# A change to a kernel

A Trainium2 kernel in Tile. Each change is traced through the code before it is run; then its result is given, and at the end why.

## The inputs

From the reference program:

~~~python
D_MODEL = 1024
BATCH = 1
SEQ = 512
DEPTH = 1
BRANCH_WIDTH = D_MODEL // 2
N_BRANCH = 3
HGRN_KEY = 128
HGRN_VAL = 128
HGRN_HEADS = BRANCH_WIDTH // HGRN_KEY
HGRN_CHUNK = 64
LB_FLOOR = 1e-30
CONV_K = 3
SG_CHUNK = 128
SG_GROUPS = 4
SG_GROUP_DIM = BRANCH_WIDTH // SG_GROUPS
D_FF = 4 * D_MODEL
NORM_EPS = 1e-6
LN_EPS = 1e-5
IN_COLS = 9 * BRANCH_WIDTH + N_BRANCH * D_MODEL
kernel_name = 'hybrid_hgrn2_shortconv_spatialgate_block'
_first_inputs = setup_inputs
_narrow_inputs = setup_inputs
_drawn_inputs = setup_inputs
def setup_inputs(seed: int = 0) -> dict:
    key = jax.random.key(seed)
    ks = jax.random.split(key, 17)
    W, D = BRANCH_WIDTH, D_MODEL
    nrm = jax.random.normal
    f32 = jnp.float32
    return {
        'x': nrm(ks[0], (BATCH, SEQ, D), f32),
        'w_in': nrm(ks[1], (DEPTH, D, IN_COLS), f32) * D ** -0.5,
        'g_mix': 1.0 + 0.01 * nrm(ks[2], (DEPTH, D), f32),
        'lower_bounds': 0.1 * nrm(ks[3], (DEPTH, W), f32),
        'g_hgrn_out': 1.0 + 0.01 * nrm(ks[4], (DEPTH, W), f32),
        'w_conv': nrm(ks[5], (DEPTH, CONV_K, W), f32) * CONV_K ** -0.5,
        'sg_ln_g': 1.0 + 0.01 * nrm(ks[6], (DEPTH, W), f32),
        'sg_ln_b': 0.01 * nrm(ks[7], (DEPTH, W), f32),
        'w_sg': nrm(ks[8], (DEPTH, SG_GROUPS, SG_CHUNK, SG_CHUNK), f32) * SG_CHUNK ** -0.5,
        'b_sg': 1.0 + 0.01 * nrm(ks[9], (DEPTH, SG_GROUPS, SG_CHUNK), f32),
        'w_branch': nrm(ks[10], (DEPTH, N_BRANCH, W, D), f32) * W ** -0.5,
        'w_o': nrm(ks[11], (DEPTH, D, D), f32) * D ** -0.5,
        'g_ffn': 1.0 + 0.01 * nrm(ks[12], (DEPTH, D), f32),
        'w_ff1': nrm(ks[13], (DEPTH, D, D_FF), f32) * D ** -0.5,
        'w_ff2': nrm(ks[14], (DEPTH, D_FF, D), f32) * D_FF ** -0.5,
        'g_final': 1.0 + 0.01 * nrm(ks[15], (D,), f32),
    }
def setup_inputs(seed=0):
    import zlib
    import numpy as np
    out = dict(_first_inputs(seed))
    spreads = {}
    factors = {'g_mix': 14.915,
     'g_hgrn_out': 64.0,
     'sg_ln_g': 64.0,
     'sg_ln_b': 64.0,
     'b_sg': 64.0,
     'g_ffn': 56.992,
     'g_final': 32.634}
    for name, (base, spread) in spreads.items():
        noise = np.random.default_rng([zlib.crc32(name.encode()), seed]).standard_normal(out[name].shape)
        drawn = base * np.exp(spread * noise) if base else spread * noise
        out[name] = __import__('jax').numpy.asarray(drawn.astype(out[name].dtype))
    for name, factor in factors.items():
        out[name] = (out[name] * factor).astype(out[name].dtype)
    return out
def setup_inputs(seed=0):
    out = dict(_narrow_inputs(seed))
    wider = {'g_hgrn_out': 12.0,
     'sg_ln_g': 12.0,
     'sg_ln_b': 12.0,
     'b_sg': 12.0,
     'g_ffn': 6.5,
     'g_final': 6.39}
    for name, times in wider.items():
        mean = out[name].mean()
        out[name] = (mean + times * (out[name] - mean)).astype(out[name].dtype)
    return out
def setup_inputs(seed=0):
    import zlib
    import numpy as np
    out = dict(_drawn_inputs(seed))
    spreads = {}
    factors = {'g_hgrn_out': 35.166, 'sg_ln_g': 2.914, 'sg_ln_b': 2.935}
    for name, (base, spread) in spreads.items():
        noise = np.random.default_rng([zlib.crc32(name.encode()), seed]).standard_normal(out[name].shape)
        drawn = base * np.exp(spread * noise) if base else spread * noise
        out[name] = __import__('jax').numpy.asarray(drawn.astype(out[name].dtype))
    for name, factor in factors.items():
        out[name] = (out[name] * factor).astype(out[name].dtype)
    return out
~~~

## The kernel

This version passes the check below. Lines that stand in the diff are not repeated here, as marked.

~~~python
from contextlib import ExitStack
import concourse.bass as bass
import concourse.tile as tile
from concourse import mybir
from concourse._compat import with_exitstack
F32 = mybir.dt.float32
F32R = mybir.dt.float32r
U8 = mybir.dt.uint8
AF = mybir.ActivationFunctionType
ALU = mybir.AluOpType
P = 128
S = 512
D = 1024
KD = D // P
BW = 512
NH = 4
DFF = 4096
NF = DFF // P
GF = 4
NG = NF // GF
EPS = 1e-6
# ... lines 22 to 27 stand in the diff
@with_exitstack
def trunk_kernel(ctx: ExitStack, tc, xT, w_f, w_t, w_bc, w_a, w_o, w_1, w_2, vecs, rows, w_sg, cst, lmask, out):
    nc = tc.nc
# ... lines 31 to 38 stand in the diff
        uid[0] += 1
        return f"{s}_{uid[0]}"
    def ct(shape, name, dt=F32):
        return cp.tile(shape, dt, name=name, tag=name)
    def xslot(i, dt):
        return rp.tile([P, S], dt, tag=f"x{i}", name=nm("x"))
    def zslot(i, dt):
        return rp.tile([P, S], dt, tag=f"z{i}", name=nm("z"))
    def hslot(i, dt):
# ... lines 48 to 55 stand in the diff
        return e.tensor_tensor(out=o, in0=a, in1=b, op=op)
    def raw():
        return wp.tile([P, 2 * S], F32, tag="raw", name=nm("raw"))
    def split(src, hi, lo):
        act.activation(hi, src, AF.Copy)
        tt(dve, lo, src, f(hi), ALU.subtract)
    def load_w(dram):
        r = raw()
        nc.sync.dma_start(r, dram)
        hi = wp.tile([P, 2 * S], F32R, tag="wh", name=nm("wh"))
        lo = wp.tile([P, 2 * S], F32R, tag="wl", name=nm("wl"))
        split(r, hi, lo)
        return hi, lo
    def mm3(o, lh, ll, rh, rl, start, stop):
        pe.matmul(o, lh, rh, start=start, stop=False)
        pe.matmul(o, lh, rl, start=False, stop=False)
        pe.matmul(o, ll, rh, start=False, stop=stop)
# ... lines 73 to 399 stand in the diff
        hi = xslot(2 * d2, F32R)
        lo = xslot(2 * d2 + 1, F32R)
        act.activation(hi, x2[d2], AF.Copy, scale=g)
        dve.scalar_tensor_tensor(out=lo, in0=x2[d2], scalar=g, in1=f(hi), op0=ALU.mult, op1=ALU.subtract)
        x2h.append(hi)
        x2l.append(lo)
# ... lines 406 to 412 stand in the diff
        ws = [load(i) for i in range(n)]
        accs = [acc() for _ in range(n)]
        for i in range(n):
            for k in range(KD - 1):
                mm3(accs[i], ws[i][0][:, cs(k)], ws[i][1][:, cs(k)], *rhs(k), k == 0, False)
        for i in range(n):
            k = KD - 1
            mm3(accs[i], ws[i][0][:, cs(k)], ws[i][1][:, cs(k)], *rhs(k), False, True)
            done(i, accs[i])
    def full(i, load, rhs, done):
        w = load(i)
        a = acc()
        for k in range(KD):
            mm3(a, w[0][:, cs(k)], w[1][:, cs(k)], *rhs(k), k == 0, k == KD - 1)
        done(i, a)
    ld_o = lambda i: load_w(w_o[i])
    staggered(2, ld_o, lambda k: mg[k], residual)
    for d2 in range(2, KD):
        full(d2, ld_o, lambda k: mg[k], residual)
    rstd2 = ct([P, 4], "rstd2")
    r2b = ct([P, S], "rb2")
# ... lines 434 to 446 stand in the diff
        hi, lo = zslot(s0, F32R), zslot(s0 + 1, F32R)
        split(t, hi, lo)
        hid[i] = (hi, lo)
    ld_1 = lambda i: load_w(w_1[i])
    def load_2(i):
        r = raw()
        nc.sync.dma_start(r, w_2[i])
        s0 = (i % 6) * 2
        hi, lo = hslot(s0, F32R), hslot(s0 + 1, F32R)
        split(r, hi, lo)
        return hi, lo
    def ff1(g):
        i0 = g * GF
        if g == 0:
            staggered(2, ld_1, lambda k: (x2h[k], x2l[k]), ff1_done)
            i0 += 2
        for i in range(i0, (g + 1) * GF):
            full(i, ld_1, lambda k: (x2h[k], x2l[k]), ff1_done)
    def ff2(g):
        w2 = [load_2(g * GF + i) for i in range(GF)]
        for d in range(KD):
            a = acc()
            for i in range(GF):
                hh, hl = hid[g * GF + i]
                mm3(a, w2[i][0][:, cs(d)], w2[i][1][:, cs(d)], hh, hl, i == 0, i == GF - 1)
            tt(dve, x2[d], x2[d], a, ALU.add)
    def ff2_last(g):
        w2 = [load_2(g * GF + i) for i in range(GF)]
# ... lines 475 to 481 stand in the diff
                    hh, hl = hid[g * GF + i]
                    mm3(a[:, :n2], w2[i][0][:, cs(d)], w2[i][1][:, cs(d)], hh[:, tk], hl[:, tk], i == 0, i == GF - 1)
                xv = x2[d][:, tk]
                tt(dve, xv, xv, a[:, :n2], ALU.add)
# ... lines 486 to 500 stand in the diff
                nc.sync.dma_start(out[d, :, tk], xv)
    for g in range(NG):
        ff1(g)
        if g >= 1:
            ff2(g - 1)
    ff2_last(NG - 1)
def _prepare(inp):
    import numpy as np
    a = {n: np.asarray(v) for n, v in inp.items()}
    w_in = a["w_in"][0]
    blk = w_in.reshape(KD, P, 60, P).transpose(2, 1, 0, 3).reshape(60, P, D)
    w_f = np.concatenate([blk[0:8], blk[12:16], blk[16:32], blk[36:]], axis=0)
    tok = w_in.reshape(4, 2, P, 15, BW).transpose(3, 0, 2, 1, 4).reshape(15, 4, P, 2 * BW)
# ... lines 514 to 520 stand in the diff
        return v.reshape(-1, P).T
    conv = a["w_conv"][0].reshape(3, 4, P).transpose(2, 1, 0).reshape(P, 12)
    vecs = np.concatenate([col(a["g_mix"][0]), col(a["lower_bounds"][0]), col(a["g_hgrn_out"][0]), conv,
                           col(a["g_ffn"][0]), col(a["g_final"]), col(a["sg_ln_g"][0]), col(a["sg_ln_b"][0])], axis=1)
    rows = a["b_sg"][0].reshape(1, -1)
    w_sg = a["w_sg"][0].transpose(2, 0, 1).reshape(P, 4 * P)
    i = np.arange(P)
    cst = np.concatenate([np.eye(P), i[:, None] <= i[None, :]], axis=1).astype(np.float32)
    s, t = i[:, None], i[None, :]
    ms = [(s <= t) & (s // 2 == t // 2)]
    for m in (2, 4, 8, 16, 32, 64):
        ms.append((s // (2 * m) == t // (2 * m)) & (s % (2 * m) < m) & (t % (2 * m) >= m))
    lmask = np.concatenate(ms, axis=1).astype(np.float32)
    return dict(xT=a["x"][0].T.reshape(KD, P, S), w_f=w_f, w_t=w_t, w_bc=w_bc, w_a=w_a, w_o=fm(a["w_o"][0], KD),
                w_1=fm(a["w_ff1"][0], NF), w_2=a["w_ff2"][0].reshape(NF, P, D), vecs=vecs, rows=rows, w_sg=w_sg,
                cst=cst, lmask=lmask)
def kernel(**inputs):
    import numpy as np
    import concourse.bacc as bacc
    from concourse.bass_utils import run_bass_kernel_spmd
    nc = bacc.Bacc("TRN2", target_bir_lowering=False, num_devices=1)
    arrays, args = {}, []
    for name, arr in _prepare(inputs).items():
        arr = np.ascontiguousarray(arr)
        arrays[name] = arr
        args.append(nc.dram_tensor(name, arr.shape, mybir.dt.from_np(arr.dtype), kind="ExternalInput").ap())
    args.append(nc.dram_tensor("out", (KD, P, S), F32, kind="ExternalOutput").ap())
    with tile.TileContext(nc) as tc:
        trunk_kernel(tc, *args)
    r = run_bass_kernel_spmd(nc, [arrays], core_ids=[0])
    o = np.asarray(r.results[0]["out"]).reshape(D, S)
    return np.ascontiguousarray(o.T).reshape(1, S, D)
~~~

## The check

Each version is built for the chip and then run in the instruction-level simulator with its race detector on. The run must end, and the outputs must be finite and agree with the reference within bounds. A version can fail by a data race, a semaphore race, a deadlock, NaN or inf, wrong values, a read of memory that it has not written, or a refusal by the build. The simulator fills memory that was never written with NaN and refuses most reads of bytes that still belong to an earlier tile. Tile gives a tile its slot at its first write; tiles of one tag take their slots in the order in which the code first writes them, while other ready work may be reordered; a deadlock over slots is found when the kernel is built.

## Change 1, to the kernel above

~~~diff
--- before.py
+++ after.py
@@ -22,6 +22,7 @@
 LN_EPS = 1e-5
 LB_FLOOR = 1e-30
 LOG_SHIFT = 50
+WARM = 9
 LN2 = 0.6931471805599453
 V_GMIX, V_LB, V_GH, V_CONV, V_GFFN, V_GFIN, V_LG, V_LB2, V_N = 0, 8, 12, 16, 28, 36, 44, 48, 52
 C_ID, C_TRI, C_N = 0, 128, 256
@@ -31,8 +32,7 @@
     cp = ctx.enter_context(tc.tile_pool(name="cp", bufs=1))
     wp = ctx.enter_context(tc.tile_pool(name="wp", bufs=3))
     rp = ctx.enter_context(tc.tile_pool(name="rp", bufs=1))
-    pa = ctx.enter_context(tc.tile_pool(name="pa", bufs=4, space=bass.MemoryType.PSUM))
-    px = ctx.enter_context(tc.tile_pool(name="px", bufs=4, space=bass.MemoryType.PSUM))
+    pa = ctx.enter_context(tc.tile_pool(name="pa", bufs=8, space=bass.MemoryType.PSUM))
     dve, act, pool, pe = nc.vector, nc.scalar, nc.gpsimd, nc.tensor
     uid = [0]
     def nm(s):
@@ -48,8 +48,6 @@
         return rp.tile([P, 2 * S], dt, tag=f"h{i}", name=nm("h"))
     def acc():
         return pa.tile([P, S], F32, tag="acc", name=nm("acc"))
-    def aux():
-        return px.tile([P, S], F32, tag="aux", name=nm("aux"))
     def f(ap):
         return ap.bitcast(F32)
     def tt(e, o, a, b, op):
@@ -73,327 +71,508 @@
     def cs(k, n=P):
         return slice(k * n, (k + 1) * n)
     vec = ct([P, V_N], "vec")
-    nc.gpsimd.dma_start(vec, vecs)
-    ones = ct([P, P], "ones")
-    pool.memset(ones, 1.0)
-    xh, xl = [], []
-    sq_tot = ct([P, S], "sq_tot")
-    wt0 = []
-    for k in range(KD):
-        r = raw()
-        xr, wr = r[:, :S], r[:, S:]
-        nc.sync.dma_start(xr, xT[k])
-        nc.sync.dma_start(wr, w_t[0, k // 2, :, cs(k % 2, S)])
-        hi = xslot(2 * k, F32R)
-        lo = xslot(2 * k + 1, F32R)
-        g = vec[:, V_GMIX + k:V_GMIX + k + 1]
-        act.activation(hi, xr, AF.Copy, scale=g)
-        dve.scalar_tensor_tensor(out=lo, in0=xr, scalar=g, in1=f(hi), op0=ALU.mult, op1=ALU.subtract)
-        wh = wp.tile([P, S], F32R, tag="wh", name=nm("wh"))
-        wl = wp.tile([P, S], F32R, tag="wl", name=nm("wl"))
-        split(wr, wh, wl)
-        wt0.append((wh, wl))
-        if k == 0:
-            act.activation(sq_tot, xr, AF.Square)
-        else:
-            sq = wp.tile([P, S], F32, tag="tmp", name=nm("sq"), bufs=6)
-            act.activation(sq, xr, AF.Square)
-            tt(pool, sq_tot, sq_tot, sq, ALU.add)
-        xh.append(hi)
-        xl.append(lo)
-        if k == 0:
-            a4 = [acc() for _ in range(4)]
-        for t in range(4):
-            mm3(a4[t], hi[:, cs(t)], lo[:, cs(t)], wh, wl, k == 0, k == KD - 1)
     cons = ct([P, C_N], "cons")
-    nc.gpsimd.dma_start(cons, cst)
     ident = cons[:, C_ID:C_ID + P]
     tri = cons[:, C_TRI:C_TRI + P]
     lm = ct([P, 7 * P], "lm", U8)
-    lf = raw()
-    nc.gpsimd.dma_start(lf[:, :7 * P], lmask)
-    dve.tensor_copy(lm, lf[:, :7 * P])
     sgb = ct([P, S], "sgb")
-    nc.gpsimd.dma_start(sgb, rows.to_broadcast([P, S]))
     wsm = ct([P, 4 * P], "wsm")
-    nc.gpsimd.dma_start(wsm, w_sg)
-    lb = vec[:, V_LB:V_LB + 4]
-    s4 = [ct([P, 4], f"s4_{i}") for i in range(6)]
-    tt(dve, s4[0], lb, lb, ALU.subtract)
-    act.activation(s4[0], s4[0], AF.Exp)
-    dve.reciprocal(s4[1], s4[0])
-    tt(dve, s4[0], s4[0], s4[1], ALU.mult)
-    tt(dve, s4[0], s4[0], s4[0], ALU.subtract)
-    lbs = s4[0]
-    cl = s4[1]
-    dve.tensor_scalar(out=cl, in0=lbs, scalar1=LB_FLOOR, scalar2=float(2.0 ** LOG_SHIFT), op0=ALU.max, op1=ALU.mult)
-    act.activation(cl, cl, AF.Ln)
-    dve.tensor_scalar(out=cl, in0=cl, scalar1=-LOG_SHIFT * LN2, scalar2=None, op0=ALU.add)
-    om = s4[2]
-    dve.tensor_scalar(out=om, in0=lbs, scalar1=-1.0, scalar2=1.0, op0=ALU.mult, op1=ALU.add)
-    al = s4[3]
-    act.activation(al, om, AF.Ln)
-    amc = s4[4]
-    tt(dve, amc, al, cl, ALU.subtract)
-    def rsqrt_cols(src_ps, n, inv, eps, name, dst=None):
-        a = wp.tile([P, 4], F32, tag="ra", name=nm("ra"))
-        s = wp.tile([P, 4], F32, tag="rs", name=nm("rs"))
-        r = dst if dst is not None else wp.tile([P, 4], F32, tag="rr", name=nm("rr"))
-        dve.tensor_scalar(out=a[:, :n], in0=src_ps, scalar1=inv, scalar2=eps, op0=ALU.mult, op1=ALU.add)
+    ones = ct([P, P], "ones")
+    one1 = ct([P, 1], "one1")
+    rstd = ct([P, 4], "rstd")
+    rb = ct([P, S], "rb")
+    rb2 = ct([P, S], "rb2")
+    def tmp(w=S):
+        return wp.tile([P, w], F32, tag="tmp", name=nm("tmp"), bufs=6)
+    def rsqrt_cols(src, n, inv, eps, dst):
+        a = wp.tile([P, 4], F32, tag="ra", name=nm("ra"), bufs=4)
+        s = wp.tile([P, 4], F32, tag="rs", name=nm("rs"), bufs=4)
+        r = dst
+        dve.tensor_scalar(out=a[:, :n], in0=src, scalar1=inv, scalar2=eps, op0=ALU.mult, op1=ALU.add)
         act.activation(s[:, :n], a[:, :n], AF.Sqrt)
         dve.reciprocal(r[:, :n], s[:, :n])
         tt(dve, s[:, :n], r[:, :n], r[:, :n], ALU.mult)
         tt(dve, s[:, :n], s[:, :n], a[:, :n], ALU.mult)
         dve.tensor_scalar(out=s[:, :n], in0=s[:, :n], scalar1=-0.5, scalar2=1.5, op0=ALU.mult, op1=ALU.add)
         tt(dve, r[:, :n], r[:, :n], s[:, :n], ALU.mult)
-        return r
+    def col4():
+        return wp.tile([P, 4], F32, tag="rr", name=nm("rr"), bufs=6)
     def col_sums(ps, src, n=4):
         for t in range(n):
             pe.matmul(ps[:, t:t + 1], src[:, cs(t)], ones[:, 0:1], start=True, stop=True)
-    def bcast(ps, cols, n=4):
-        dg = wp.tile([P, S], F32, tag="tmp", name=nm("dg"), bufs=6)
+    def diag(cols, n=4):
+        dg = tmp()
         for t in range(n):
             dve.tensor_scalar(out=dg[:, cs(t)], in0=ident, scalar1=cols[:, t:t + 1], scalar2=None, op0=ALU.mult)
+        return dg
+    def spread(ps, dg, n=4):
         for t in range(n):
             pe.matmul(ps[:, cs(t)], ones, dg[:, cs(t)], start=True, stop=True)
-    rstd = ct([P, 4], "rstd")
-    cps = aux()
-    col_sums(cps, sq_tot)
-    rsqrt_cols(cps[:, :4], 4, 1.0 / D, EPS, "r1", rstd)
-    rb = ct([P, S], "rb")
-    rb2 = ct([P, S], "rb2")
-    bps = aux()
-    bcast(bps, rstd)
-    act.activation(rb, bps, AF.Copy)
-    tt(pool, rb2, rb, rb, ALU.mult)
-    iv = ct([P, 4, BW], "iv")
-    for t in range(4):
-        act.activation(iv[:, t, :], a4[t], AF.Copy, scale=rstd[:, t:t + 1])
-    def proj(dram):
-        wh, wl = load_w(dram)
-        a = acc()
-        for k in range(KD):
-            mm3(a, wh[:, cs(k)], wl[:, cs(k)], xh[k], xl[k], k == 0, k == KD - 1)
-        return a
-    zt = [[(zslot((n * 4 + c) * 2, F32R), zslot((n * 4 + c) * 2 + 1, F32R)) for c in range(4)] for n in range(3)]
-    def lmk(i):
-        return lm[:, cs(i)].unsqueeze(1).to_broadcast([P, 4, P])
     def v4(ap):
         return ap.rearrange("p (b s) -> p b s", b=4)
-    def hgrn(h):
-        hs = [hslot((h % 2) * 6 + i, F32) for i in range(6)]
-        fp, t1, y, kk, qs, sg, A, go, QB, a256, a128, att = [hs[i // 2][:, cs(i % 2, S)] for i in range(12)]
-        a = proj(w_f[4 + h])
+    def vcol(i):
+        return vec[:, i:i + 1]
+    xh, xl = [], []
+    kk = [None] * NH
+    A = [None] * NH
+    iv = []
+    vln = []
+    heads = []
+    zt = [[None] * 4 for _ in range(3)]
+    part = {}
+    mg = []
+    s4 = [ct([P, 4], f"s4_{i}") for i in range(5)]
+    lbs, cl, om, al, amc = s4
+    units = []
+    pre, post = {}, {}
+    def at(table, slot, fn, *a):
+        table.setdefault(slot, []).append((fn, a))
+    def unit(src, mm, ev=None, n=2 * S):
+        units.append((src, n, mm, ev))
+        return len(units) - 1
+    def proj(j, ev):
+        def mm(w):
+            a = acc()
+            for k in range(KD):
+                mm3(a, w[0][:, cs(k)], w[1][:, cs(k)], xh[k], xl[k], k == 0, k == KD - 1)
+            return a
+        return unit(w_f[j], mm, ev)
+    def ev_f(h, a):
+        kk[h] = zslot(2 * h, F32)
+        A[h] = zslot(2 * h + 1, F32)
+        hs = [hslot(h * 4 + i, F32) for i in range(4)]
+        names = ("QA", "t1", "QB", "y", "q", "R", "go", "att")
+        d = {n: hs[i // 2][:, cs(i % 2, S)] for i, n in enumerate(names)}
+        heads.append(d)
+        fp = d["QA"]
         tt(dve, fp, a, rb, ALU.mult)
-        act.activation(t1, fp, AF.Abs)
-        act.activation(t1, t1, AF.Exp, scale=-1.0)
-        act.activation(t1, t1, AF.Ln, bias=1.0)
-        dve.scalar_tensor_tensor(out=y, in0=fp, scalar=0.0, in1=t1, op0=ALU.min, op1=ALU.subtract)
-        act.activation(kk, fp, AF.Sigmoid, scale=-1.0)
-        pool.tensor_scalar(out=kk, in0=kk, scalar1=om[:, h:h + 1], scalar2=0.0, op0=ALU.mult, op1=ALU.add)
-        act.activation(t1, y, AF.Abs, bias=amc[:, h:h + 1])
-        act.activation(t1, t1, AF.Exp, scale=-1.0)
-        act.activation(t1, t1, AF.Ln, bias=1.0)
-        dve.tensor_scalar(out=y, in0=y, scalar1=al[:, h:h + 1], scalar2=cl[:, h:h + 1], op0=ALU.add, op1=ALU.max)
-        tt(dve, A, y, t1, ALU.add)
-        a = proj(w_f[h])
-        tt(dve, qs, a, rb, ALU.mult)
-        act.activation(sg, qs, AF.Sigmoid)
-        tt(pool, qs, qs, sg, ALU.mult)
-        a = proj(w_f[8 + h])
-        tt(dve, go, a, rb, ALU.mult)
-        act.activation(go, go, AF.Sigmoid)
-        return dict(h=h, k=kk, q=qs, A=A, R=sg, go=go, QA=fp, QB=QB, a256=a256, a128=a128[:, :256], att=att, t1=t1, y=y)
-    def hgrn_mix(d):
-        h, kk, qs, A, R = d["h"], d["k"], d["q"], d["A"], d["R"]
-        att = d["att"]
-        pool.memset(att, 0.0)
-        def halves(ap, m):
-            v = ap.rearrange("p (b two m) -> p b two m", two=2, m=m)
-            return v[:, :, 0, :], v[:, :, 1, :]
-        def level_ps(lh, rh, mi):
-            ps = aux()
+        act.activation(kk[h], fp, AF.Sigmoid, scale=-1.0)
+        act.activation(d["t1"], fp, AF.Abs)
+        pool.memset(d["att"], 0.0)
+    def ev_q(h, a):
+        d = heads[h]
+        tt(dve, d["q"], a, rb, ALU.mult)
+        act.activation(d["R"], d["q"], AF.Sigmoid)
+        tt(pool, d["q"], d["q"], d["R"], ALU.mult)
+        pool.memset(d["R"], 0.0)
+    def ev_go(h, a):
+        tt(dve, heads[h]["go"], a, rb, ALU.mult)
+    def go_sig():
+        for d in heads:
+            act.activation(d["go"], d["go"], AF.Sigmoid)
+    def bounds():
+        lb = vec[:, V_LB:V_LB + 4]
+        tt(dve, lbs, lb, lb, ALU.subtract)
+        act.activation(lbs, lbs, AF.Exp)
+        dve.reciprocal(cl, lbs)
+        tt(dve, lbs, lbs, cl, ALU.mult)
+        tt(dve, lbs, lbs, lbs, ALU.subtract)
+        dve.tensor_scalar(out=cl, in0=lbs, scalar1=LB_FLOOR, scalar2=float(2.0 ** LOG_SHIFT), op0=ALU.max, op1=ALU.mult)
+        dve.tensor_scalar(out=om, in0=lbs, scalar1=-1.0, scalar2=1.0, op0=ALU.mult, op1=ALU.add)
+    def bounds2():
+        act.activation(cl, cl, AF.Ln)
+        act.activation(al, om, AF.Ln)
+        dve.tensor_scalar(out=cl, in0=cl, scalar1=-LOG_SHIFT * LN2, scalar2=None, op0=ALU.add)
+        tt(dve, amc, al, cl, ALU.subtract)
+    def keys():
+        for h in range(NH):
+            pool.tensor_scalar(out=kk[h], in0=kk[h], scalar1=om[:, h:h + 1], scalar2=0.0, op0=ALU.mult, op1=ALU.add)
+    def softplus():
+        for d in heads:
+            act.activation(d["t1"], d["t1"], AF.Exp, scale=-1.0)
+    def softplus2():
+        for d in heads:
+            act.activation(d["t1"], d["t1"], AF.Ln, bias=1.0)
+    def decay1():
+        for h, d in enumerate(heads):
+            dve.scalar_tensor_tensor(out=d["y"], in0=d["QA"], scalar=0.0, in1=d["t1"], op0=ALU.min, op1=ALU.subtract)
+            act.activation(d["t1"], d["y"], AF.Abs, bias=amc[:, h:h + 1])
+    def decay2():
+        for h, d in enumerate(heads):
+            dve.tensor_scalar(out=d["y"], in0=d["y"], scalar1=al[:, h:h + 1], scalar2=cl[:, h:h + 1], op0=ALU.add, op1=ALU.max)
+            tt(dve, A[h], d["y"], d["t1"], ALU.add)
+    def halves(ap, m):
+        v = ap.rearrange("p (b two m) -> p b two m", two=2, m=m)
+        if m == 1:
+            v = v[:, :, :, 0]
+            return v[:, :, 0], v[:, :, 1]
+        return v[:, :, 0, :], v[:, :, 1, :]
+    def prep(pair, l):
+        m = 2 ** l
+        for h in pair:
+            d = heads[h]
+            e = d["t1"]
+            af, as_ = halves(A[h], m)
+            rf, _ = halves(d["R"], m)
+            if l == 0:
+                act.activation(e[:, :256], as_, AF.Exp, scale=0.5)
+            else:
+                ef, es = halves(e, m)
+                act.activation(ef, rf, AF.Exp)
+                act.activation(es, as_, AF.Exp)
+            nb = S // (2 * m)
+            if m < 256:
+                at_, rt_ = (as_, af) if m == 1 else (as_[:, :, m - 1:m].to_broadcast([P, nb, m]),
+                                                     af[:, :, m - 1:m].to_broadcast([P, nb, m]))
+                tt(pool, rf, rf, at_, ALU.add)
+                tt(pool, as_, as_, rt_, ALU.add)
+        for h in pair:
+            d = heads[h]
+            e = d["t1"]
+            qk = d["QA"] if l % 2 == 0 else d["QB"]
+            kf, ks = halves(kk[h], m)
+            qf, qs = halves(d["q"], m)
+            of, os = halves(qk, m)
+            if l == 0:
+                dve.reciprocal(e[:, 256:], e[:, :256])
+                tt(dve, os, qs, e[:, :256], ALU.mult)
+                tt(dve, of, qf, e[:, 256:], ALU.mult)
+                nf, ns = halves(d["QB"], 1)
+                tt(dve, nf, kf, e[:, :256], ALU.mult)
+                tt(dve, ns, ks, e[:, 256:], ALU.mult)
+            else:
+                ef, es = halves(e, m)
+                tt(dve, of, ef, kf, ALU.mult)
+                tt(dve, os, es, qs, ALU.mult)
+    def level(pair, l):
+        m = 2 ** l
+        for h in pair:
+            d = heads[h]
+            qk = d["QA"] if l % 2 == 0 else d["QB"]
+            kl = d["QB"] if l == 0 else qk
+            ps = acc()
+            d["ps"] = ps
+            if m <= 64:
+                for b in range(4):
+                    pe.matmul(ps[:, cs(b)], kl[:, cs(b)], qk[:, cs(b)], start=True, stop=True)
+            elif m == 128:
+                for j in range(2):
+                    pe.matmul(ps[:, cs(j)], qk[:, cs(2 * j)], qk[:, cs(2 * j + 1)], start=True, stop=True)
+            else:
+                for j in range(2):
+                    pe.matmul(ps[:, cs(j, 256)], qk[:, cs(j)], qk[:, 256:], start=True, stop=True)
+    def take(pair, l):
+        m = 2 ** l
+        for h in pair:
+            d = heads[h]
+            ps = d["ps"]
+            if m <= 64:
+                mk = lm[:, cs(l)].unsqueeze(1).to_broadcast([P, 4, P])
+                dve.copy_predicated(v4(d["att"]), mk, v4(ps))
+            elif m == 128:
+                act.activation(d["y"][:, :256], ps[:, :256], AF.Copy)
+            else:
+                act.activation(d["R"], ps, AF.Copy)
+    def mix(pair):
+        for h in pair:
+            d = heads[h]
+            o = acc()
+            d["ps"] = o
             for b in range(4):
-                pe.matmul(ps[:, cs(b)], lh[:, cs(b)], rh[:, cs(b)], start=True, stop=True)
-            dve.copy_predicated(v4(att), lmk(mi), v4(ps))
-        EX = d["t1"]
-        E, Ei = EX[:, :256], EX[:, 256:]
-        a0, a1 = (v[:, :, 0] for v in halves(A, 1))
-        act.activation(E, a1, AF.Exp, scale=0.5)
-        dve.reciprocal(Ei, E)
-        q0, q1 = (v[:, :, 0] for v in halves(qs, 1))
-        k0, k1 = (v[:, :, 0] for v in halves(kk, 1))
-        Q0, Q1 = (v[:, :, 0] for v in halves(d["QA"], 1))
-        K0, K1 = (v[:, :, 0] for v in halves(d["QB"], 1))
-        tt(dve, Q1, q1, E, ALU.mult)
-        tt(dve, Q0, q0, Ei, ALU.mult)
-        tt(dve, K0, k0, E, ALU.mult)
-        tt(dve, K1, k1, Ei, ALU.mult)
-        level_ps(d["QB"], d["QA"], 0)
-        pool.memset(R, 0.0)
-        m = 1
-        li = 1
-        EXs = [d["t1"], d["y"]]
-        QKs = [d["QA"], d["QB"]]
-        while m < 256:
-            Af, As = halves(A, m)
-            Rf, _ = halves(R, m)
-            nb = S // (2 * m)
-            tt(pool, Rf, Rf, As[:, :, m - 1:m].to_broadcast([P, nb, m]), ALU.add)
-            tt(pool, As, As, Af[:, :, m - 1:m].to_broadcast([P, nb, m]), ALU.add)
-            m *= 2
-            EX = EXs[li % 2]
-            QK = QKs[li % 2]
-            _, As = halves(A, m)
-            Rf, _ = halves(R, m)
-            Ef, Es = halves(EX, m)
-            act.activation(Ef, Rf, AF.Exp)
-            act.activation(Es, As, AF.Exp)
-            kf, _ = halves(kk, m)
-            _, q2 = halves(qs, m)
-            Kf, Qs = halves(QK, m)
-            tt(dve, Kf, Ef, kf, ALU.mult)
-            tt(dve, Qs, Es, q2, ALU.mult)
-            if m <= 64:
-                level_ps(QK, QK, li)
-            elif m == 128:
-                ps = aux()
-                for j in range(2):
-                    pe.matmul(ps[:, cs(j)], QK[:, cs(2 * j)], QK[:, cs(2 * j + 1)], start=True, stop=True)
-                act.activation(d["a128"], ps[:, :256], AF.Copy)
-            else:
-                ps = aux()
-                for j in range(2):
-                    pe.matmul(ps[:, cs(j, 256)], QK[:, cs(j)], QK[:, 256:], start=True, stop=True)
-                act.activation(d["a256"], ps, AF.Copy)
-            li += 1
-        o = aux()
-        def v(b):
-            return iv[:, b, cs(h)]
-        for b in range(4):
-            pe.matmul(o[:, cs(b)], v(b), att[:, cs(b)], start=b == 0, stop=False)
-        for j in range(2):
-            pe.matmul(o[:, cs(2 * j + 1)], v(2 * j), d["a128"][:, cs(j)], start=False, stop=False)
-        for j in range(2):
-            pe.matmul(o[:, 256:], v(j), d["a256"][:, cs(j, 256)], start=False, stop=j == 1)
-        sq = d["QA"]
-        act.activation(sq, o, AF.Square)
-        c = aux()
-        col_sums(c, sq)
-        r = rsqrt_cols(c[:, :4], 4, 1.0 / P, EPS, "rh")
-        bp = aux()
-        bcast(bp, r)
-        t = d["t1"]
-        dve.scalar_tensor_tensor(out=t, in0=o, scalar=vec[:, V_GH + h:V_GH + h + 1], in1=d["go"], op0=ALU.mult, op1=ALU.mult)
-        tt(dve, t, t, bp, ALU.mult)
-        hi, lo = zt[0][h]
-        split(t, hi, lo)
-    def conv(c):
-        tl = [wp.tile([P, S + 2], F32, tag="tmp", name=nm("cz"), bufs=6),
-              wp.tile([P, S], F32, tag="tmp", name=nm("cy"), bufs=6)]
-        z, y = tl
-        wc = [vec[:, V_CONV + 3 * c + i:V_CONV + 3 * c + i + 1] for i in range(3)]
+                pe.matmul(o[:, cs(b)], iv[b][:, cs(h)], d["att"][:, cs(b)], start=b == 0, stop=False)
+            for j in range(2):
+                pe.matmul(o[:, cs(2 * j + 1)], iv[2 * j][:, cs(h)], d["y"][:, cs(j)], start=False, stop=False)
+            for j in range(2):
+                pe.matmul(o[:, 256:], iv[j][:, cs(h)], d["R"][:, cs(j, 256)], start=False, stop=j == 1)
+    def mix_take(pair):
+        for h in pair:
+            d = heads[h]
+            act.activation(d["QA"], d["ps"], AF.Square)
+            act.activation(d["QB"], d["ps"], AF.Copy)
+    def head_ss(pair):
+        for h in pair:
+            d = heads[h]
+            d["ps"] = acc()
+            col_sums(d["ps"], d["QA"])
+    def head_norm(pair):
+        for h in pair:
+            d = heads[h]
+            r = col4()
+            rsqrt_cols(d["ps"][:, :4], 4, 1.0 / P, EPS, r)
+            d["dg"] = diag(r)
+            dve.scalar_tensor_tensor(out=d["t1"], in0=d["QB"], scalar=vcol(V_GH + h), in1=d["go"], op0=ALU.mult, op1=ALU.mult)
+    def head_spread(pair):
+        for h in pair:
+            d = heads[h]
+            d["ps"] = acc()
+            spread(d["ps"], d["dg"])
+    def head_out(pair):
+        for h in pair:
+            d = heads[h]
+            tt(dve, d["t1"], d["t1"], d["ps"], ALU.mult)
+            zt[0][h] = (zslot(2 * h, F32R), zslot(2 * h + 1, F32R))
+            split(d["t1"], *zt[0][h])
+    def v_mm(j):
+        def mm(w):
+            if j == 0:
+                part["v"] = [acc() for _ in range(4)]
+            a4 = part["v"]
+            for k2 in range(2):
+                k = 2 * j + k2
+                for t in range(4):
+                    mm3(a4[t], xh[k][:, cs(t)], xl[k][:, cs(t)], w[0][:, cs(k2, S)], w[1][:, cs(k2, S)], k == 0, k == KD - 1)
+        return mm
+    def ev_v(_):
+        for t in range(4):
+            vt = zslot(8 + t, F32)
+            act.activation(vt, part["v"][t], AF.Copy, scale=rstd[:, t:t + 1])
+            vln.append(vt)
+    def v_gelu():
+        for t in range(4):
+            act.activation(vln[t], vln[t], AF.Gelu_apprx_tanh)
+    st = ct([P, 4, 6], "bnst")
+    mv = ct([P, 4, 2], "bnmv")
+    def v_stats():
+        for t in range(4):
+            dve.bn_stats(st[:, t, :], vln[t])
+            dve.bn_aggr(mv[:, t, :], st[:, t, :])
+    def v_norm():
+        r = col4()
+        rsqrt_cols(mv[:, :, 1], 4, 1.0, LN_EPS, r)
+        for t in range(4):
+            dve.tensor_scalar(out=vln[t], in0=vln[t], scalar1=mv[:, t, 0:1], scalar2=r[:, t:t + 1], op0=ALU.subtract, op1=ALU.mult)
+    us = []
+    def ev_u(g, a):
+        u = zslot(16 + 2 * g, F32)
+        us.append(u)
+        tt(dve, u, a, rb, ALU.mult)
+    def u_gelu():
+        for u in us:
+            act.activation(u, u, AF.Gelu_apprx_tanh)
+    def sg_rows():
+        w4 = wsm.rearrange("p (g t) -> p g t", g=4)
+        tt(pool, w4, w4, tri.unsqueeze(1).to_broadcast([P, 4, P]), ALU.mult)
+    def sg_rowsum():
+        rs = acc()
+        part["rs"] = rs
+        for g in range(4):
+            pe.matmul(rs[:, cs(g)], ones, wsm[:, cs(g)], start=True, stop=True)
+    def sg_bias():
+        for g in range(4):
+            dve.scalar_tensor_tensor(out=sgb[:, cs(g)], in0=part["rs"][:, cs(g)], scalar=vcol(V_LB2 + g), in1=sgb[:, cs(g)], op0=ALU.mult, op1=ALU.add)
+    def sg_mm(g):
+        ps = acc()
+        part["sg"] = ps
+        for n in range(4):
+            pe.matmul(ps[:, cs(n)], vln[n][:, cs(g)], wsm[:, cs(g)], start=True, stop=True)
+    def sg_out(g):
+        sv = tmp()
+        dve.scalar_tensor_tensor(out=v4(sv), in0=v4(part["sg"]), scalar=vcol(V_LG + g),
+                                 in1=sgb[:, cs(g)].unsqueeze(1).to_broadcast([P, 4, P]), op0=ALU.mult, op1=ALU.add)
+        tt(pool, sv, sv, us[g], ALU.mult)
+        part["sv", g] = sv
+    def sg_split(g):
+        zt[2][g] = (zslot(16 + 2 * g, F32R), zslot(17 + 2 * g, F32R))
+        split(part["sv", g], *zt[2][g])
+    def ev_cg(c, a):
+        y = tmp()
+        part["cy"] = y
+        tt(dve, y, a, rb2, ALU.mult)
+    def ev_xc(c, a):
+        z = tmp(S + 2)
         pool.memset(z[:, 0:2], 0.0)
-        a = proj(w_f[16 + c])
-        tt(dve, y, a, rb2, ALU.mult)
-        a = proj(w_f[20 + c])
-        tt(dve, z[:, 2:], a, y, ALU.mult)
-        y = wp.tile([P, S], F32, tag="tmp", name=nm("cy"), bufs=6)
-        pool.tensor_scalar(out=y, in0=z[:, 0:S], scalar1=wc[0], scalar2=0.0, op0=ALU.mult, op1=ALU.add)
+        tt(dve, z[:, 2:], a, part["cy"], ALU.mult)
+        y = tmp()
+        wc = [vcol(V_CONV + 3 * c + i) for i in range(3)]
+        act.activation(y, z[:, 0:S], AF.Copy, scale=wc[0])
         dve.scalar_tensor_tensor(out=y, in0=z[:, 1:S + 1], scalar=wc[1], in1=y, op0=ALU.mult, op1=ALU.add)
         dve.scalar_tensor_tensor(out=y, in0=z[:, 2:S + 2], scalar=wc[2], in1=y, op0=ALU.mult, op1=ALU.add)
         tt(pool, y, y, rb, ALU.mult)
-        a = proj(w_f[12 + c])
-        zz = z[:, :S]
-        tt(dve, zz, a, y, ALU.mult)
-        hi, lo = zt[1][c]
-        split(zz, hi, lo)
-    vln = ct([P, 4, BW], "vln")
-    wsm4 = wsm.rearrange("p (g t) -> p g t", g=4)
-    tt(pool, wsm4, wsm4, tri.unsqueeze(1).to_broadcast([P, 4, P]), ALU.mult)
-    def sg_values():
+        part["cz"] = y
+    def ev_bg(c, a):
+        y = part["cz"]
+        tt(dve, y, a, y, ALU.mult)
+        zt[1][c] = (zslot(8 + 2 * c, F32R), zslot(9 + 2 * c, F32R))
+        split(y, *zt[1][c])
+    def ev_gate(d, n, a):
+        g = tmp()
+        part[n] = g
+        tt(dve, g, a, rb, ALU.mult)
+        act.activation(g, g, AF.Sigmoid)
+    def branch(w, o0, n):
+        a = acc()
+        for k in range(4):
+            mm3(a, w[0][:, o0 + k * P:o0 + (k + 1) * P], w[1][:, o0 + k * P:o0 + (k + 1) * P],
+                zt[n][k][0], zt[n][k][1], k == 0, k == 3)
+        return a
+    def ev_bc(d, a):
+        for i, n in enumerate((1, 2)):
+            tt(dve, part[n], a[i], part[n], ALU.mult)
+        tt(pool, part[1], part[1], part[2], ALU.add)
+    def ev_a(d, a):
+        tt(dve, part[0], a, part[0], ALU.mult)
+        tt(dve, part[0], part[0], part[1], ALU.add)
+        mt = hslot(d, F32R)
+        split(part[0], mt[:, :S], mt[:, S:])
+        mg.append((mt[:, :S], mt[:, S:]))
+    for h in range(NH):
+        proj(4 + h, lambda a, h=h: ev_f(h, a))
+        proj(h, lambda a, h=h: ev_q(h, a))
+    for j in range(4):
+        unit(w_t[1, j], v_mm(j), ev_v if j == 3 else None)
+    for g in range(4):
+        proj(24 + g, lambda a, g=g: ev_u(g, a))
+    for h in range(NH):
+        proj(8 + h, lambda a, h=h: ev_go(h, a))
+    for c in range(4):
+        proj(16 + c, lambda a, c=c: ev_cg(c, a))
+        proj(20 + c, lambda a, c=c: ev_xc(c, a))
+        proj(12 + c, lambda a, c=c: ev_bg(c, a))
+    for d in range(KD):
+        for n in (1, 2, 0):
+            proj(28 + n * KD + d, lambda a, d=d, n=n: ev_gate(d, n, a))
+        unit(w_bc[d], lambda w: (branch(w, 0, 1), branch(w, S, 2)), lambda a, d=d: ev_bc(d, a))
+        unit(w_a[d], lambda w: branch(w, 0, 0), lambda a, d=d: ev_a(d, a), S)
+    at(pre, 3, sg_rows)
+    at(post, 4, sg_rowsum)
+    at(pre, 6, sg_bias)
+    at(pre, 8, bounds)
+    at(pre, 8, softplus)
+    at(pre, 9, bounds2)
+    at(pre, 9, softplus2)
+    at(pre, 9, keys)
+    at(pre, 9, decay1)
+    at(pre, 10, softplus)
+    at(pre, 10, softplus2)
+    at(pre, 10, decay2)
+    pairs = ((0, 1), (2, 3))
+    for p in range(2):
+        for l in range(9):
+            s0 = 11 + 2 * l + p
+            at(post, s0 + 1, level, pairs[p], l)
+            at(pre, s0 + 2, take, pairs[p], l)
+            at(pre, s0, prep, pairs[p], l)
+        s0 = 11 + 18 + p
+        at(post, s0, mix, pairs[p])
+        at(pre, s0 + 1, mix_take, pairs[p])
+        at(post, s0 + 1, head_ss, pairs[p])
+        at(pre, s0 + 2, head_norm, pairs[p])
+        at(post, s0 + 2, head_spread, pairs[p])
+        at(pre, s0 + 3, head_out, pairs[p])
+    at(pre, 14, v_gelu)
+    at(pre, 15, v_stats)
+    at(pre, 17, u_gelu)
+    at(pre, 17, v_norm)
+    for g in range(4):
+        at(post, 17 + g, sg_mm, g)
+        at(pre, 18 + g, sg_out, g)
+        at(pre, 19 + g, sg_split, g)
+    at(pre, 21, go_sig)
+    raws, ws = {}, {}
+    def issue(i):
+        src, n, _, _ = units[i]
+        r = raw()
+        nc.sync.dma_start(r[:, :n], src)
+        raws[i] = r
+    def split_hi(i):
+        n = units[i][1]
+        hi = wp.tile([P, 2 * S], F32R, tag="wh", name=nm("wh"))
+        lo = wp.tile([P, 2 * S], F32R, tag="wl", name=nm("wl"))
+        act.activation(hi[:, :n], raws[i][:, :n], AF.Copy)
+        ws[i] = (hi, lo)
+    def split_lo(i):
+        n = units[i][1]
+        hi, lo = ws[i]
+        tt(dve, lo[:, :n], raws.pop(i)[:, :n], f(hi[:, :n]), ALU.subtract)
+    with tc.manual_schedule():
+        dve.memset(ones, 1.0)
+        act.activation(one1, ones[:, 0:1], AF.Copy)
+        nc.scalar.dma_start(vec, vecs)
+        warm = acc()
+        for i in range(WARM):
+            pe.matmul(warm[:, :P], ones, ones, start=True, stop=True)
+        xr = [zslot(k, F32) for k in range(KD)]
+        rw = []
+        for k in range(KD):
+            nc.sync.dma_start(xr[k], xT[k])
+            if k % 2 == 0:
+                rw.append(raw() if k < 6 else hslot(0, F32))
+            nc.sync.dma_start(rw[-1][:, cs(k % 2, S)], w_t[0, k // 2, :, cs(k % 2, S)])
+        nc.sync.dma_start(cons, cst)
+        lf = hslot(1, F32)
+        nc.sync.dma_start(lf[:, :7 * P], lmask)
+        nc.sync.dma_start(sgb, rows.to_broadcast([P, S]))
+        nc.sync.dma_start(wsm, w_sg)
+        sq_tot = tmp()
         a4 = [acc() for _ in range(4)]
-        for kk in range(4):
-            wh, wl = load_w(w_t[1, kk])
-            for k2 in range(2):
-                k = 2 * kk + k2
+        for k in range(KD):
+            hi = xslot(2 * k, F32R)
+            lo = xslot(2 * k + 1, F32R)
+            xh.append(hi)
+            xl.append(lo)
+            g = vcol(V_GMIX + k)
+            if k % 2 == 0:
+                wh = wp.tile([P, 2 * S], F32R, tag="wh", name=nm("wh"))
+                wl = wp.tile([P, 2 * S], F32R, tag="wl", name=nm("wl"))
+            c = cs(k % 2, S)
+            act.activation(hi, xr[k], AF.Copy, scale=g)
+            act.activation(wh[:, c], rw[k // 2][:, c], AF.Copy)
+            dve.scalar_tensor_tensor(out=lo, in0=xr[k], scalar=g, in1=f(hi), op0=ALU.mult, op1=ALU.subtract)
+            tt(dve, wl[:, c], rw[k // 2][:, c], f(wh[:, c]), ALU.subtract)
+            if k == 0:
+                act.activation(sq_tot, xr[k], AF.Square)
+            else:
+                sq = tmp()
+                act.activation(sq, xr[k], AF.Square)
+                tt(pool, sq_tot, sq_tot, sq, ALU.add)
+            for rnd in range(3):
                 for t in range(4):
-                    mm3(a4[t], xh[k][:, cs(t)], xl[k][:, cs(t)], wh[:, cs(k2, S)], wl[:, cs(k2, S)], k == 0, k == KD - 1)
+                    lh = (hi, hi, lo)[rnd][:, cs(t)]
+                    rh = (wh, wl, wh)[rnd][:, c]
+                    pe.matmul(a4[t], lh, rh, start=k == 0 and rnd == 0, stop=k == KD - 1 and rnd == 2)
+            if k == 3:
+                issue(0)
+            if k == 5:
+                issue(1)
+                split_hi(0)
+                split_lo(0)
+                cps = acc()
+            if k == 6:
+                issue(2)
+                col_sums(cps, sq_tot)
+                rsqrt_cols(cps[:, :4], 4, 1.0 / D, EPS, rstd)
+                dg = diag(rstd)
+        issue(3)
+        bps = acc()
+        spread(bps, dg)
+        dve.tensor_copy(lm, lf[:, :7 * P])
         for t in range(4):
-            vt = vln[:, t, :]
-            act.activation(vt, a4[t], AF.Gelu_apprx_tanh, scale=rstd[:, t:t + 1])
-        st = ct([P, 4, 6], "bnst")
-        mv = ct([P, 4, 2], "bnmv")
-        for t in range(4):
-            dve.bn_stats(st[:, t, :], vln[:, t, :])
-            dve.bn_aggr(mv[:, t, :], st[:, t, :])
-        r = rsqrt_cols(mv[:, :, 1], 4, 1.0, LN_EPS, "rl")
-        for t in range(4):
-            vt = vln[:, t, :]
-            dve.tensor_scalar(out=vt, in0=vt, scalar1=mv[:, t, 0:1], scalar2=r[:, t:t + 1], op0=ALU.subtract, op1=ALU.mult)
-        rs = aux()
-        for g in range(4):
-            pe.matmul(rs[:, cs(g)], ones, wsm[:, cs(g)], start=True, stop=True)
-        for g in range(4):
-            b = vec[:, V_LB2 + g:V_LB2 + g + 1]
-            dve.scalar_tensor_tensor(out=sgb[:, cs(g)], in0=rs[:, cs(g)], scalar=b, in1=sgb[:, cs(g)], op0=ALU.mult, op1=ALU.add)
-    def sg_out(g):
-        a = proj(w_f[24 + g])
-        u = wp.tile([P, S], F32, tag="tmp", name=nm("su"), bufs=6)
-        tt(dve, u, a, rb, ALU.mult)
-        act.activation(u, u, AF.Gelu_apprx_tanh)
-        ps = aux()
-        for n in range(4):
-            pe.matmul(ps[:, cs(n)], vln[:, n, cs(g)], wsm[:, cs(g)], start=True, stop=True)
-        sv = wp.tile([P, S], F32, tag="tmp", name=nm("sv"), bufs=6)
-        dve.scalar_tensor_tensor(out=v4(sv), in0=v4(ps), scalar=vec[:, V_LG + g:V_LG + g + 1],
-                                 in1=sgb[:, cs(g)].unsqueeze(1).to_broadcast([P, 4, P]), op0=ALU.mult, op1=ALU.add)
-        tt(pool, sv, sv, u, ALU.mult)
-        hi, lo = zt[2][g]
-        split(sv, hi, lo)
-    pend = []
-    for h in range(NH):
-        pend.append(hgrn(h))
-        if h >= 1:
-            hgrn_mix(pend[h - 1])
-    sg_values()
-    hgrn_mix(pend[3])
-    for c in range(4):
-        conv(c)
-    for g in range(4):
-        sg_out(g)
-    mg = []
-    wa = None
-    for d in range(KD):
-        gt = [wp.tile([P, S], F32, tag="tmp", name=nm("g"), bufs=6) for i in range(3)]
-        order = (1, 2, 0)
-        for i, n in enumerate(order):
-            a = proj(w_f[28 + n * KD + d])
-            tt(dve, gt[i], a, rb, ALU.mult)
-            act.activation(gt[i], gt[i], AF.Sigmoid)
-        wbc = load_w(w_bc[d])
-        if d % 2 == 0:
-            wa = load_w(w_a[d // 2])
-        for i, n in enumerate(order):
-            wh, wl = wa if n == 0 else wbc
-            o0 = (d % 2) * S if n == 0 else (n - 1) * S
-            a = acc()
-            for k in range(4):
-                mm3(a, wh[:, o0 + k * P:o0 + (k + 1) * P], wl[:, o0 + k * P:o0 + (k + 1) * P],
-                    zt[n][k][0], zt[n][k][1], k == 0, k == 3)
-            tt(dve, gt[i], a, gt[i], ALU.mult)
-        tt(pool, gt[0], gt[0], gt[1], ALU.add)
-        tt(dve, gt[2], gt[0], gt[2], ALU.add)
-        mt = hslot(d, F32R)
-        split(gt[2], mt[:, :S], mt[:, S:])
-        mg.append((mt[:, :S], mt[:, S:]))
+            vt = zslot(12 + t, F32)
+            act.activation(vt, a4[t], AF.Copy, scale=rstd[:, t:t + 1])
+            iv.append(vt)
+        act.activation(rb, bps, AF.Copy)
+        tt(pool, rb2, rb, rb, ALU.mult)
+        split_hi(1)
+        split_lo(1)
+        last = None
+        for i in range(len(units)):
+            if i + 4 < len(units):
+                issue(i + 4)
+            if i + 2 < len(units):
+                split_hi(i + 2)
+            if last is not None and last[0] is not None:
+                last[0](last[1])
+            hooks = pre.get(i, [])
+            for fn, a in hooks:
+                if fn is take:
+                    fn(*a)
+            if i + 2 < len(units):
+                split_lo(i + 2)
+            for fn, a in hooks:
+                if fn is not take:
+                    fn(*a)
+            _, _, mm, ev = units[i]
+            last = (ev, mm(ws.pop(i)))
+            for fn, a in post.get(i, []):
+                fn(*a)
+        last[0](last[1])
     x2 = []
     for k in range(KD):
         t = zslot(k, F32)
         nc.sync.dma_start(t, xT[k])
         x2.append(t)
     x2h, x2l = [], []
-    sq2 = ct([P, S], "sq_tot")
+    sq2 = ct([P, S], "sgb")
     def residual(d2, a):
         tt(dve, x2[d2], x2[d2], a, ALU.add)
         g = vec[:, V_GFFN + d2:V_GFFN + d2 + 1]
@@ -406,7 +585,7 @@
         if d2 == 0:
             act.activation(sq2, x2[d2], AF.Square)
         else:
-            sq = wp.tile([P, S], F32, tag="tmp", name=nm("sq"), bufs=6)
+            sq = tmp()
             act.activation(sq, x2[d2], AF.Square)
             tt(pool, sq2, sq2, sq, ALU.add)
     def staggered(n, load, rhs, done):
@@ -434,13 +613,13 @@
     hid = {}
     def ff1_done(i, a):
         if i == 0:
-            c = aux()
+            c = acc()
             col_sums(c, sq2)
-            rsqrt_cols(c[:, :4], 4, 1.0 / D, EPS, "r2", rstd2)
-            b = aux()
-            bcast(b, rstd2)
+            rsqrt_cols(c[:, :4], 4, 1.0 / D, EPS, rstd2)
+            b = acc()
+            spread(b, diag(rstd2))
             act.activation(r2b, b, AF.Copy)
-        t = wp.tile([P, S], F32, tag="tmp", name=nm("fr"), bufs=6)
+        t = tmp()
         dve.scalar_tensor_tensor(out=t, in0=a, scalar=0.0, in1=r2b, op0=ALU.max, op1=ALU.mult)
         act.activation(t, t, AF.Square)
         s0 = 8 + (i // GF % 2) * 8 + (i % GF) * 2
@@ -475,7 +654,7 @@
         n2 = S // 2
         for half in range(2):
             tk = slice(half * n2, (half + 1) * n2)
-            tot = wp.tile([P, n2], F32, tag="tmp", name=nm("ft"), bufs=6)
+            tot = tmp()[:, :n2]
             for d in range(KD):
                 a = acc()
                 for i in range(GF):
@@ -486,15 +665,16 @@
                 if d == 0:
                     act.activation(tot, xv, AF.Square)
                 else:
-                    sq = wp.tile([P, S], F32, tag="tmp", name=nm("sq"), bufs=6)
+                    sq = tmp()
                     act.activation(sq[:, :n2], xv, AF.Square)
                     tt(pool, tot, tot, sq[:, :n2], ALU.add)
                 act.activation(xv, xv, AF.Copy, scale=vec[:, V_GFIN + d:V_GFIN + d + 1])
-            c = aux()
+            c = acc()
             col_sums(c, tot, 2)
-            r = rsqrt_cols(c[:, :2], 2, 1.0 / D, EPS, "rf")
-            b = aux()
-            bcast(b, r, 2)
+            r = col4()
+            rsqrt_cols(c[:, :2], 2, 1.0 / D, EPS, r)
+            b = acc()
+            spread(b, diag(r, 2), 2)
             for d in range(KD):
                 xv = x2[d][:, tk]
                 tt(dve, xv, xv, b[:, :n2], ALU.mult)
@@ -514,7 +694,7 @@
     w_t = np.stack([tok[2], tok[8]])
     wb = a["w_branch"][0].reshape(3, 4, P, KD, P).transpose(3, 0, 2, 1, 4).reshape(KD, 3, P, BW)
     w_bc = np.concatenate([wb[:, 1], wb[:, 2]], axis=2)
-    w_a = np.concatenate([wb[0::2, 0], wb[1::2, 0]], axis=2)
+    w_a = wb[:, 0]
     def fm(w, n):
         return w.reshape(KD, P, n, P).transpose(2, 1, 0, 3).reshape(n, P, D)
     def col(v):
~~~

### Trace

1. The hunks in order.
 - `WARM = 9`.
 - Pool `px` (4 banks) goes; `pa` becomes bufs=8, tag `acc`. `aux()` is removed.
 - The front half is rewritten as a list `units` with `pre`/`post` hooks, run inside `tc.manual_schedule()`. Head state moves to `z0..z7` and `h0..h15`, values to `z12..z15`, gate values to `z8..z11`, gate inputs to even slots `z16..z22`. Branch outputs `zt` take all of `z0..z23`. `iv` and `vln` leave pool `cp`.
 - `sq2` takes tag `sgb`.
 - The FFN tail uses `acc`, `tmp`, `diag`, `spread`.
 - `w_a` becomes one `[P, 512]` slab per d.

2. PSUM: does one tag of eight banks suffice? The prologue holds `warm`, four `a4`, `cps` and `bps`, seven in all. In the loop, `part["v"]` holds four banks from unit 8 to `ev_v` at i=12, and `level` first runs at post 12. From there a pair holds two banks from `post s0+1` to `pre s0+2`, a projection holds one, and `sg` or the row sum one. Eight suffice.

3. Space in bytes per partition.
 - `cp`: vec 224, ones 512, cons 1024, lm 896, sgb, wsm, rb and rb2 8192, small tiles about 384; total about 11232.
 - `wp`: raw, wh and wl 3*3*4096 = 36864; tmp 6*2080 = 12480; ra, rs and rr 448; total 49792.
 - `rp`: x 16*2048 = 32768; z 24*2048 = 49152; h 16*4096 = 65536; total 147456.
 - The sum is about 208480 against about 212992 usable (the Trainium skill's SBUF page: roughly 208 KiB after the scratch). About 4.5 KB is left, and the tags are those printed.

4. Weight buffers, three each. `issue(0)` at k=3 needs the first `rw`, whose last read is at k=1. `issue(3)` follows `split_lo(0)` at k=5. In the loop `issue(i + 4)` needs the raw of unit i+1, which was split one trip earlier. For `wh`, the order is k0, k2, k4, unit 0, k6, unit 1, unit 2. Unit 2 at i=0 finds units 0 and 1 live and the k6 tile already consumed, so one slot is free. In steady state units i, i+1 and i+2 are live. This closes.

5. Unit numbers. Heads take 0..7 (f0, q0, f1, q1, ...), `w_t[1]` 8..11, u 12..15, go 16..19, and conv 20..31 in the order cg, xc, bg. An eviction runs one trip later, through `last[0](last[1])` near the top of trip i+1.

6. Decay values. `ev_f(3)` runs at i=7 and `ev_q(3)` at i=8. Then `softplus` at pre 8 gives exp(-|f|), and `softplus2` at pre 9 gives the log. `decay1` makes y and |y+amc|. At pre 10 both functions run again, then `decay2`. Is the second call a duplicate? No: it handles the second log-sum, as the removed code did with its second Exp and Ln. `amc` is written by `bounds2` before `decay1`.

7. Scan levels. Level 0 uses QA and QB; level l then reads R and A after l updates, and the updates stop at m=128. `copy_predicated` uses masks 0..6, and m=128 and 256 go to y and R by copy. R is last read by `prep` at l=8 before `take` overwrites it. y is free after `decay2`. Values agree with the removed loop.

8. Slot reuse of z tags (bufs=1), each as new writer against last reader of the old tile.
 - z0..z7: `ev_f` at i=1,3,5,7 after the `xr` reads in the prologue; fine. `head_out` at pre 32 and 33 comes after the last `prep` at 27 and 28; fine.
 - z16..z23: `sg_split(g)` at pre 19+g comes after `sg_out(g)` at pre 18+g read `us[g]`; fine.
 - z8..z11: `ev_bg(0)` at i=23 and `ev_bg(1)` at i=26; `vln` is last read by `sg_mm(3)` at post 20; fine.
 - z12..z15 remain: `zt[1][c] = (zslot(8 + 2 * c, F32R), zslot(9 + 2 * c, F32R))` with c=2 gives z12 and z13, which held `iv[0]` and `iv[1]` from `vt = zslot(12 + t, F32)`.

9. When is `iv` last read? By `mix`, in `pe.matmul(o[:, cs(b)], iv[b][:, cs(h)], ...)`. Its slot is `s0 = 11 + 18 + p`, so post 29 for pair 0 and post 30 for pair 1. `ev_bg(2)` belongs to unit 28 (c=2: 26, 27, 28), so it runs at i=29, near the top of that trip. Its `split` writes z12 and z13 before either `mix` has been written in program order.

10. Could the write simply wait while `mix` goes ahead? The first write of z12 is `act.activation(hi, ...)` on ScalarE. It needs the release of `iv[0]`, which waits for both `mix` calls. `mix` of pair 0 reads `d["R"]`, written by `take(pair, 8)` at pre 29 with `act.activation(d["R"], ps, AF.Copy)`. In trip 29 the `last[0]` call precedes the `take` hooks, so that copy stands behind the blocked split on the same engine. `mix` of pair 1 needs its `take` at pre 30, also behind it. The cycle is: z12 write, release of `iv[0]`, `mix`, `take` on ScalarE, z12 write. The Trainium skill's PSUM page says ScalarE's queue is strict FIFO, so nothing passes the blocked instruction on the engine.

11. Would a scheduler reorder ScalarE's work to break it? No data dependence forces the split first, so free reordering could. The block, however, is issued under `with tc.manual_schedule():`, and the hand-placed slots make sense only if written order is kept. The remaining c=3 goes to z14 and z15 at i=32, after post 30, and would be safe.

12. Remaining places. `branch(w, 0, 0)` reads `zt[0]`, first at unit 36, after `head_out` at 33. `hslot(d)` for `mg` starts at i=37, after the heads finish. `w_a[d]` is 512 wide and issued with n=S. `sq2` in slot `sgb` follows the last `sg_out`. `r2b` still shares tag `rb2`, whose last read is in the conv evictions.

13. Weighing: the only fault found is the z12/z13 reuse one trip too early. In written order it is a closed wait, met when the slots are assigned, before any value is computed. The forecast is a deadlock at build; the doubt is whether the manual schedule leaves ScalarE free to reorder.

Verdict before the run: it deadlocks (chance of passing: 9 in 100).

### Result

The version deadlocked.

~~~text
DeadlockException: Deadlock detected!
Tile raw_293_1984 (needed by I-1985, InstDMACopy from kernel.py::465) is waiting for a slot of tag 'raw' of pool 'wp' (bufs=3); all of that tag's slots are held by raw_268_1818, raw_275_1867, raw_283_1922.
Tile z_286_1928 (needed by I-1930, InstActivation from kernel.py::58) is waiting for a slot of tag 'z12' of pool 'rp' (bufs=1); all of that tag's slots are held by z_62_348.
If the tiles on a line above must be live at the same time, raise bufs= for their tag or give some of them another tag.
  line 728, in kernel: with tile.TileContext(nc) as tc:
~~~

## Trying a fix

Steps 9 and 10 found it: `z_286_1928` is the `zt[1][2]` high half; `z_62_348`, holding `z12`, is `iv[0]`. `raw_293_1984` only queues behind the blocked splits. Separately, `col_sums(cps, sq_tot)` runs at `k == 6`, omitting the square of `xr[7]`; both places are mended.

~~~diff
--- before.py
+++ after.py
@@ -301,5 +301,6 @@
             d = heads[h]
             tt(dve, d["t1"], d["t1"], d["ps"], ALU.mult)
-            zt[0][h] = (zslot(2 * h, F32R), zslot(2 * h + 1, F32R))
+            s0 = 12 if h == 0 else 2 * h
+            zt[0][h] = (zslot(s0, F32R), zslot(s0 + 1, F32R))
             split(d["t1"], *zt[0][h])
     def v_mm(j):
@@ -383,5 +384,6 @@
         y = part["cz"]
         tt(dve, y, a, y, ALU.mult)
-        zt[1][c] = (zslot(8 + 2 * c, F32R), zslot(9 + 2 * c, F32R))
+        s0 = 0 if c == 2 else 8 + 2 * c
+        zt[1][c] = (zslot(s0, F32R), zslot(s0 + 1, F32R))
         split(y, *zt[1][c])
     def ev_gate(d, n, a):
@@ -530,7 +532,7 @@
             if k == 6:
                 issue(2)
-                col_sums(cps, sq_tot)
-                rsqrt_cols(cps[:, :4], 4, 1.0 / D, EPS, rstd)
-                dg = diag(rstd)
+        col_sums(cps, sq_tot)
+        rsqrt_cols(cps[:, :4], 4, 1.0 / D, EPS, rstd)
+        dg = diag(rstd)
         issue(3)
         bps = acc()
~~~

The exchange adds no slot. At i=29 z0 and z1 are free, since `prep` of pair 0 last read `kk[0]` and `A[0]` at pre 27. `head_out` of head 0 takes z12 and z13 at pre 32, after both `mix` calls. Moving the column sums past the loop counts all eight squares and keeps seven banks in the prologue. The remaining risk is a further hidden fault in the large rewrite, such as space or wrong values; a pass is likelier than not. Chance of passing: 80 in 100.

The patched version passed the check.

The pass confirms that exchanging the z tags ends the deadlock, for the check; the patched version was not run on a chip. The patch cures the fault, adds no order to the conv and keeps the whole change. Moving the column sums was not tested alone, so no run proves that it was needed; by the code it restores `xr[7]`.

## Why change 1 failed

The deciding rule, that under a manual schedule the release of a slot must not wait on work that stands behind the slot's next first write on the same engine, comes from the code and the message. Before the change `iv` had its own tile, `ct([P, 4, BW], "iv")`, so no conv output could wait for the slot of `iv`. As for the sum, the removed code called `col_sums` after its loop over all eight k.

On a chip. The build stops while the instructions are being ordered, so no program exists and nothing reaches a chip.

The trace in hindsight. Steps 8 to 10 decided it, and hold. Step 13 is false in "one trip too early": the write is in trip 29 and the last `mix` at the end of trip 30, so trip 31 is the first safe one, two trips later. Step 11 rested on a guess that manual order is kept; the result agrees with it. Step 2 is loose: the row sum's bank is last read at pre 6, before `level` starts, and at posts 29 to 31 both pairs hold two banks each, four in all; eight still suffice. The space sum recounts to 208480 bytes, and the patched version built. No step noticed that `col_sums(cps, sq_tot)` stood under `k == 6`, ahead of the k=7 addition; the first run stopped before any value was computed.

To carry over. When a tile moves from its own buffer to a shared tag under a manual schedule, compare the written place of the new tile's first write with that of the old tile's last read, counting the one-trip delay of evictions and every hook offset. A write that stands first deadlocks where that read needs work that stands behind the write on the same engine and no slot of the tag can come free without that work.
